# A change to a kernel

A Trainium2 kernel in Tile. Each change is traced through the code before it is run; then its result is given, and at the end why.

## The inputs

From the reference program:

~~~python
D_MODEL = 2048
BATCH = 1
SEQ = 256
DEPTH = 1
GRID_W = 64
CTX_LEN = 256
D_MIX = D_MODEL
HG_WIDTH = D_MIX // 2
HG_HEADS = 8
HG_DK = HG_WIDTH // HG_HEADS
HG_DV = HG_WIDTH // HG_HEADS
HG_CHUNK = 64
RG_WIDTH = D_MIX - HG_WIDTH
RG_BLOCKS = 8
RG_BW = RG_WIDTH // RG_BLOCKS
RG_CONV = 4
RG_C = 8.0
FFN_CONV = 3
D_FF = 11 * D_MODEL // 4
N_PROJ = 5 * HG_WIDTH + 2 * RG_WIDTH
EPS = 1e-6
kernel_name = "hybrid_hgrn2_rglru_dit_trunk"
_first_inputs = setup_inputs
_narrow_inputs = setup_inputs
~~~

The reference program's inputs, by name, type and shape:

~~~text
x: float32 [1, 256, 2048]
c: float32 [1, 2048]
ctx: float32 [1, 256, 2048]
c_ctx: float32 [2048]
w_mod: float32 [1, 2048, 12288]
b_mod: float32 [1, 12288]
norm_g: float32 [1, 4, 2048]
w_in: float32 [1, 2048, 7168]
hg_lower_bounds: float32 [1, 2, 1024]
hg_norm_g: float32 [1, 1024]
rg_conv_w: float32 [1, 4, 1024]
rg_conv_b: float32 [1, 1024]
rg_wa: float32 [1, 2, 8, 128, 128]
rg_ba: float32 [1, 2, 1024]
rg_wx: float32 [1, 2, 8, 128, 128]
rg_bx: float32 [1, 2, 1024]
rg_lambda: float32 [1, 2, 1024]
w_out: float32 [1, 2048, 2048]
ffn_w_up: float32 [1, 2048, 11264]
ffn_conv_w: float32 [1, 3, 11264]
ffn_conv_b: float32 [1, 11264]
ffn_w_down: float32 [1, 5632, 2048]
~~~

## The kernel

This version passes the check below. Parts that the changes do not touch are left out, as marked.

~~~python
from contextlib import ExitStack
import numpy as np
import concourse.bass as bass
import concourse.tile as tile
from concourse import mybir
from concourse._compat import with_exitstack
F32 = mybir.dt.float32
F32R = mybir.dt.float32r
U8 = mybir.dt.uint8
AF = mybir.ActivationFunctionType
OP = mybir.AluOpType
PSUM = bass.MemoryType.PSUM
D = 2048
KC = D // 128
T = 256
NH = 8
DFF = 11 * D // 4
NJ = DFF // 128
GW = 64
GR = T // GW
EPS = 1e-6
_SM = {}
# ... lines 23 to 27 left out
SMALL = _off
EARLY = [("rx", 0), ("rx", 1), ("rx", 2), ("zf", 0), ("zb", 0), ("v", 0)]
ORDER = [("q", 0), ("zf", 1), ("zb", 1), ("rx", 3), ("v", 1), ("q", 1),
# ... lines 31 to 37 left out
BASE = {"q": 0, "zf": 8, "zb": 16, "v": 24, "g": 32, "rx": 40, "rg": 48}
# ... lines 39 to 57 left out
):
    nc = tc.nc
    ctx.enter_context(tc.manual_schedule())
    pe, act, dve, pool = nc.tensor, nc.scalar, nc.vector, nc.gpsimd
    def sub(t, off, dims):
        return bass.AP(tensor=t.tensor, offset=t.offset + off, ap=[list(t.ap[0])] + dims)
    cp = ctx.enter_context(tc.tile_pool(name="cp", bufs=1))
    wp = ctx.enter_context(tc.tile_pool(name="wp", bufs=1))
    mp = ctx.enter_context(tc.tile_pool(name="mp", bufs=2))
    psm = ctx.enter_context(tc.tile_pool(name="psm", bufs=3, space=PSUM))
    psl = ctx.enter_context(tc.tile_pool(name="psl", bufs=2, space=PSUM))
    pss = ctx.enter_context(tc.tile_pool(name="pss", bufs=1, space=PSUM))
    psx = ctx.enter_context(tc.tile_pool(name="psx", bufs=1, space=PSUM))
    def mbank():
        return psm.tile([128, 512], F32, name="mb", tag="mb")
    def lbank():
        return psl.tile([128, 512], F32, name="lv", tag="lv")
    turn = {"s": 0}
    def sbank(which=None):
        if which is None:
            which = turn["s"] = 1 - turn["s"]
        return pss.tile([128, 512], F32, name="sd", tag=f"sd{which}")
    def xbank():
        return psx.tile([128, 512], F32, name="xb", tag="xb")
    sm = cp.tile([128, SMALL], F32, name="sm")
    nc.sync.dma_start(sm, small)
    def P(name, k=0, n=1):
        o = _SM[name] + k
        return sm[:, o:o + n]
    ident = cp.tile([128, 128], F32, name="ident")
    masks = cp.tile([128, 7, 128], U8, name="masks")
    sel = cp.tile([4, 2], F32, name="sel")
    ones = cp.tile([128, 1], F32, name="ones")
    dve.memset(ones, 1.0)
    entries = []
    gens = []
    halves = []
    fetched, ring = {}, {}
    state = {"next": 0, "split": 0, "fetch": 0}
    H = 1024
    LATER = object()
    BACK = ("rg_all", "mod2_all", "mod2_sum", "norms", "mix_gen", "transposes", "gate2", "second_norm", "gate_rows",
            "first_norm")
    RING = 3
    DEPTH = 4
    LEAD = 2
    def add_entry(**e):
        e["half0"] = len(halves)
        e["nh"] = e.get("nh", 2)
        halves.extend((len(entries), h) for h in range(e["nh"]))
        entries.append(e)
    def fetch(upto=None):
        while state["fetch"] < (upto or len(entries)):
            j = state["fetch"]
            if j >= RING:
                e = entries[j - RING]
                if state["next"] <= j - RING if e["nh"] == 0 else state["split"] < e["half0"] + e["nh"]:
                    return
            fetched[j] = wp.tile([128, D], F32, name="wf", tag="wf", bufs=RING)
            n = entries[j]["nh"] * H or D
            nc.sync.dma_start(fetched[j][:, :n], entries[j]["src"])
            state["fetch"] += 1
    def split_to(k, lo=dve):
        while state["split"] <= min(k, len(halves) - 1):
            j, h = halves[state["split"]]
            if j not in fetched:
                return
            wh = wp.tile([128, H], F32R, name="wh", tag="wh", bufs=DEPTH)
            wl = wp.tile([128, H], F32R, name="wl", tag="wl", bufs=DEPTH)
            w = fetched[j][:, h * H:(h + 1) * H]
            if entries[j].get("hi") == "dve":
                dve.tensor_copy(wh, w)
            else:
                act.activation(wh, w, AF.Copy)
            lo.tensor_tensor(wl, w, wh.bitcast(F32), op=OP.subtract)
            ring[state["split"]] = (wh, wl)
            state["split"] += 1
            fetch()
    def step(which=None):
        later = []
        for g in which or list(gens):
            try:
                if next(g) is LATER:
                    later.append(g)
            except StopIteration:
                gens.remove(g)
        for g in later:
            try:
                next(g)
            except StopIteration:
                gens.remove(g)
    def alive(*names):
        return [g for g in gens if g.__name__ in names]
    def drain():
        while gens:
            step()
    def run(upto):
        while state["next"] < upto:
            i = state["next"]
            e = entries[i]
            for name in e.get("after", ()):
                while alive(name):
                    step(alive(name))
            for c in range(e["nt"]):
                split_to(e["half0"] + c * e["nh"] // e["nt"] + LEAD)
                if "pre" in e:
                    e["pre"](c)
                step()
                e["mm"](c, (lambda h: ring[e["half0"] + h]) if e["nh"] else fetched[i])
            if e.get("done"):
                e["done"]()
            state["next"] += 1
            fetch()
    def run_group(n):
        i = state["next"]
        ps = [entries[i + b]["view"]() for b in range(n)]
        for kc in range(KC):
            for b in range(n):
                k = entries[i + b]["half0"]
                entries[i + b]["mmk"](ps[b], kc, lambda h: ring[k + h], kc)
        for b in range(n):
            entries[i + b]["done"]()
        state["next"] += n
    def tasks_after(gen):
        gens.insert(sum(g.__name__ not in BACK for g in gens), gen)
    def add_s1(src, h, n, after, view=None, hi="act", order=range(KC)):
        box = {}
        nt = n // 128
        per = KC // nt
        def start():
            box["ps"] = mbank()[:, :n] if view is None else view()
            return box["ps"]
        def mmk(ps, kc, get, i):
            wh, wl = get(kc // 8)
            w = slice(kc % 8 * 128, (kc % 8 + 1) * 128)
            hh, hl = h["hh"][:, kc, :n], h["hl"][:, kc, :n]
            pe.matmul(ps, wh[:, w], hh, start=(i == 0), stop=False)
            pe.matmul(ps, wh[:, w], hl, start=False, stop=False)
            pe.matmul(ps, wl[:, w], hh, start=False, stop=(i == KC - 1))
        def mm(c, get):
            if c == 0:
                start()
            for i in range(c * per, (c + 1) * per):
                mmk(box["ps"], order[i], get, i)
        def done():
            g = after(box["ps"])
            if g is not None:
                tasks_after(g)
        add_entry(src=src, nt=nt, mm=mm, mmk=mmk, view=start, done=done, hi=hi)
    pre = ExitStack()
    hp = tc.tile_pool(name="hp", bufs=1, side="right")
    hpool = hp.__enter__()
    h1 = {"hh": hpool.tile([128, KC, 512], F32R, name="hh"), "hl": hpool.tile([128, KC, 512], F32R, name="hl")}
    lp_ = tc.tile_pool(name="oyp", bufs=1)
    oyp = lp_.__enter__()
    oy = oyp.tile([128, KC, T], F32, name="oy")
    ot, yt = oy[:, :NH, :], oy[:, NH:, :]
    tp = pre.enter_context(tc.tile_pool(name="tp", bufs=1))
    xt = [oy.rearrange("p (k a) t -> p k (a t)", a=2), tp.tile([128, KC // 2, 512], F32, name="xt")]
    def xk(kc, n=1):
        h, k = divmod(kc, KC // 2)
        return xt[h][:, k:k + n, :] if n > 1 else xt[h][:, k, :]
    mod1 = {}
    def add_mod1(g, q, after, whole):
        rows = 2 if whole else 4
        def mm(c, get):
            if q == 0:
                mod1["ps"] = sbank(g // 4)
            ps = mod1["ps"][0:rows, :]
            for k in range(4):
                if whole:
                    pe.matmul(ps, cs[:, :, 4 * q + k], get[:, k * 512:(k + 1) * 512],
                              start=(q == 0 and k == 0), stop=(q == 3 and k == 3))
                    continue
                wh, wl = get(k // 2)
                cc = c4[:, 4 * q + k, :]
                s = slice(k % 2 * 512, (k % 2 + 1) * 512)
                pe.matmul(ps, cc, wh[:, s], start=(q == 0 and k == 0), stop=False)
                pe.matmul(ps, cc, wl[:, s], start=False, stop=(q == 3 and k == 3))
        def done():
            if q == 3:
                tasks_after(after(mod1["ps"], sel if rows == 4 else ident[0:2, 0:2]))
        add_entry(src=wmod[g, q], nt=1, nh=0 if whole else 2, mm=mm, done=done)
    s1 = cp.tile([128, 2, KC], F32, name="s1")
    sh1 = cp.tile([128, 2, KC], F32, name="sh1")
    def mod1_sums(ps, sel):
        n = sel.shape[0]
        sb = tp.tile([4, 512], F32, name="msb", tag="msb", bufs=2)[0:n, :]
        act.activation(sb, ps[0:n, :], AF.Copy)
        yield
        yield
        for j in range(4):
            pe.matmul(ps[:, 2 * j:2 * j + 2], sb[:, j * 128:(j + 1) * 128], sel, start=True, stop=True)
        yield
        return ps[:, 0:8].rearrange("p (j w) -> p w j", w=2)
    def mod1_shift(g):
        def gen(ps, sel):
            v = yield from mod1_sums(ps, sel)
            b = P("bm", 4 * g, 4)[:, None, :].to_broadcast([128, 2, 4])
            dve.tensor_tensor(sh1[:, :, 4 * g:4 * g + 4], v, b, op=OP.add)
        return gen
    def mod1_scale(g):
        def h1_gen(ps, sel):
            v = yield from mod1_sums(ps, sel)
            b = P("bm", 16 + 4 * g, 4)[:, None, :].to_broadcast([128, 2, 4])
            g0 = P("g", 4 * g, 4)[:, None, :].to_broadcast([128, 2, 4])
            d = s1[:, :, 4 * g:4 * g + 4]
            dve.tensor_tensor(d, v, b, op=OP.add)
            dve.scalar_tensor_tensor(d, d, 1.0, g0, op0=OP.add, op1=OP.mult)
            yield
            while not xdone:
                yield
            for kc in range(4 * g, 4 * g + 4):
                f = tp.tile([128, 512], F32, name="hf", tag="hf", bufs=2)
                for w in range(2):
                    t = slice(w * 256, (w + 1) * 256)
                    act.activation(h1["hh"][:, kc, t], xk(kc)[:, t], AF.Identity,
                                   bias=sh1[:, w, kc:kc + 1], scale=s1[:, w, kc:kc + 1])
                    (pool if 0 < g < 3 else dve).tensor_scalar(
                        f[:, t], xk(kc)[:, t], s1[:, w, kc:kc + 1], sh1[:, w, kc:kc + 1], op0=OP.mult, op1=OP.add)
                dve.tensor_tensor(h1["hl"][:, kc, :], f, h1["hh"][:, kc, :].bitcast(F32), op=OP.subtract)
                if kc % 2:
                    yield
        return h1_gen
    early = {}
    rgsrc, raws = {}, {}
    def add_early(g, third):
        def mm(c, get):
            wh, wl = get(0)
            b = 2 * third + c
            if g == 0:
                early[b] = (mbank, mbank, mbank, lbank, lbank, xbank)[b]()
            for k in range(4):
                kc = 4 * g + k
                w = slice(c * 512 + k * 128, c * 512 + (k + 1) * 128)
                pe.matmul(early[b], wh[:, w], h1["hh"][:, kc, :], start=(kc == 0), stop=False)
                pe.matmul(early[b], wh[:, w], h1["hl"][:, kc, :], start=False, stop=False)
                pe.matmul(early[b], wl[:, w], h1["hh"][:, kc, :], start=False, stop=(kc == KC - 1))
        def done():
            if g == 3:
                for b in range(2 * third, 2 * third + 2):
                    name, i = EARLY[b]
                    tasks_after(rx_raw(i, early[b]) if name == "rx" else raw(name, early[b]))
        add_entry(src=wearly[g, third], nt=2, nh=1, mm=mm, done=done, after=("h1_gen",))
    due = iter((15, 17, 19, 23, 25, 27, 29, 31, 32, 32, 32, 32))
    todo = [(g, third) for g in range(4) for third in range(3)]
    n = next(due)
    for i in range(32):
        g, q = divmod(i, 4)
        g, kind = divmod(g, 2)
        add_mod1(4 * kind + g, q, (mod1_shift, mod1_scale)[kind](g), i < 16)
        while todo and n == i + 1:
            add_early(*todo.pop(0))
            n = next(due, None)
    n_start = len(entries)
    afters = {
        "rx": lambda b, ps: rx_raw(b, ps), "rg": lambda b, ps: rgate_gen(b, ps), "zf": lambda h, ps: z_gen(h, 0, ps),
        "zb": lambda h, ps: z_gen(h, 1, ps), "v": lambda h, ps: v_gen(h, ps), "q": lambda h, ps: q_gen(h, ps),
        "g": lambda h, ps: g_gen(h, ps)}
    for i, (name, b) in enumerate(ORDER):
        add_s1(win[i], h1, 512 if name in ("rx", "zf", "zb", "v") else 256,
               lambda ps, name=name, b=b: afters[name](b, ps), hi="dve" if name == "rg" else "act")
    n_close = len(entries) - 2
    n_g = len(entries)
    mix = {}
    last = [0, 1, 2, 3, 4, 5, 8, 9, 10, 11, 12, 13, 14, 15, 6, 7]
    for n in range(KC):
        add_s1(wout[n], mix, 256, lambda ps, n=n: out_gen(n, ps), order=last if n == 0 else range(KC))
    n_out = len(entries)
    h2 = {}
    upbox = {}
    def up_view(j, half):
        def f():
            upbox[j, half] = (mbank, lbank)[half]()[:, :T + 2]
            return upbox[j, half]
        return f
    for j in range(NJ):
        add_s1(wup[j], h2, T + 2, lambda ps: None, view=up_view(j, 0))
        add_s1(wup[NJ + j], h2, T + 2, lambda ps, j=j: up_gen(j), view=up_view(j, 1))
    n_up = len(entries)
    dn = {}
    def down_mm(half, kc, tb, wh, wl, ns=(0, 1)):
        ah, al = dn[half * NJ + kc]
        t = slice(tb * 128, (tb + 1) * 128)
        for a, w, first, last in ((ah, wh, True, False), (ah, wl, False, False), (al, wh, False, True)):
            for n in ns:
                s = slice(n * 512, (n + 1) * 512)
                pe.matmul(dn["ps" + str(half)][tb * 2 + n], a[:, t], w[:, s],
                          start=(kc == 0 and first), stop=(kc == NJ - 1 and last))
    def add_down(half, u):
        def mm(c, get):
            kc = 2 * u + c
            if u == 0 and c == 0:
                dn["ps" + str(half)] = [lbank(), lbank(), sbank(), sbank()] if half == 0 else \
                    [xbank(), mbank(), mbank(), mbank()]
            last = u >= NJ // 2 - 2 and half == 1
            if not last:
                for tb in range(2):
                    down_mm(half, kc, tb, *get(c))
                dn.pop(half * NJ + kc)
            elif u == NJ // 2 - 2:
                dn["w", c] = get(c)
            else:
                for ns in (((0, 1),), ((0,), (1,)))[c]:
                    for k in range(4):
                        down_mm(half, NJ - 4 + k, c, *(dn["w", k] if k < 2 else get(k - 2)), ns)
                    for n in ns:
                        final(c, n)
        def pre(c):
            k = half * NJ + 2 * u + c + 2
            if k < 2 * NJ:
                act_split(k)
        def done():
            if u == NJ // 2 - 1:
                if half == 0:
                    tasks_after(down_gen())
        add_entry(src=wdn[half, u], nt=2, mm=mm, done=done, pre=pre)
    for half in range(2):
        for u in range(NJ // 2):
# ... lines 377 to 379 left out
    def load_x(q):
        nc.sync.dma_start(xk(4 * q, 4), xs[:, 4 * q:4 * q + 4, :])
    load_x(0)
    nc.sync.dma_start(ident, ident_d)
    mf32 = tp.tile([128, 7 * 128], F32, name="mf32")
    cs = cp.tile([128, 2, KC], F32, name="cs")
    c4 = cp.tile([128, KC, 4], F32R, name="c4")
    sg = tp.tile([128, 32], F32, name="csg")
    act.activation(sg, P("c", 0, 32), AF.Sigmoid)
    dve.tensor_tensor(cs.rearrange("p w k -> p (w k)"), sg, P("c", 0, 32), op=OP.mult)
    cv = cs.rearrange("p w k -> p k w")
    c4v = c4.rearrange("p k (w s) -> p k w s", s=2)
    act.activation(c4v[:, :, :, 0], cv, AF.Copy)
    dve.tensor_tensor(c4v[:, :, :, 1], cv, c4v[:, :, :, 0].bitcast(F32), op=OP.subtract)
    lb = cp.tile([128, 2 * NH], F32, name="lb")
    oml = cp.tile([128, 2 * NH], F32, name="oml")
    sp4, sp8 = P("c", 0, 16), P("c", 16, 16)
    def gate_consts():
        ss_ = tp.tile([128, 16], F32, name="lbs")
        se = tp.tile([128, 16], F32, name="lbe")
        sr = tp.tile([128, 16], F32, name="lbr")
        la = tp.tile([128, 16], F32, name="la")
        lu = tp.tile([128, 16], F32, name="lu")
        lz = tp.tile([128, 16], F32, name="lz")
        lp = tp.tile([128, 16], F32, name="lp")
        lam = P("lam", 0, 16)
        act.activation(la, lam, AF.Abs)
        act.activation(lu, la, AF.Sigmoid, scale=-1.0)
        dve.tensor_tensor(ss_, P("lb", 0, 16), P("lb", 0, 16), op=OP.subtract)
        yield
        act.activation(se, ss_, AF.Exp)
# ... lines 411 to 416 left out
        dve.tensor_tensor(se, se, sr, op=OP.mult)
        dve.tensor_tensor(lb, se, se, op=OP.subtract)
        dve.tensor_scalar(oml, lb, -1.0, 1.0, op0=OP.mult, op1=OP.add)
        yield
# ... lines 421 to 427 left out
        dve.tensor_scalar(la, lam, -1.0, 0.0, op0=OP.mult, op1=OP.max)
        dve.tensor_tensor(lp, lp, la, op=OP.add)
        dve.tensor_scalar(sp4, lp, 4.0, None, op0=OP.mult)
        dve.tensor_scalar(sp8, lp, -8.0, None, op0=OP.mult)
    dummy = cp.tile([128, 1], F32, name="dummy")
    def sqrt_table():
        act.activation(dummy, ones, AF.Sqrt)
    def rsqrt(dst, src, scale, t1, t2):
        dve.tensor_scalar(t1, src, scale, EPS, op0=OP.mult, op1=OP.add)
        act.activation(t2, t1, AF.Sqrt)
        dve.reciprocal(dst, t2)
        dve.tensor_tensor(t2, dst, dst, op=OP.mult)
        dve.scalar_tensor_tensor(t2, t2, -0.5, t1, op0=OP.mult, op1=OP.mult)
        dve.scalar_tensor_tensor(dst, t2, 1.5, dst, op0=OP.add, op1=OP.mult)
    rq = cp.tile([128, 3, 16], F32, name="rq")
    def token_sums(sqs, nb, bank=sbank):
        ps = bank()
        for b in range(nb):
            for i, sq in enumerate(sqs):
                pe.matmul(ps[:, b:b + 1], sq[:, b * 128:(b + 1) * 128], ones,
                          start=(i == 0), stop=(i == len(sqs) - 1))
        return ps[:, :nb]
    def spread(cols, nb, bank=sbank):
        ps = bank()
        for b in range(nb):
            pe.matmul(ps[:, b * 128:(b + 1) * 128], cols[:, b:b + 1].to_broadcast([128, 128]), ident,
                      start=True, stop=True)
        return ps[:, :nb * 128]
    xdone = []
    def first_norm():
        qs = tp.tile([128, 2, 512], F32, name="qs0")
        for q in range(4):
            if q < 3:
                load_x(q + 1)
            for i in range(4 * q, 4 * q + 4, 2):
                sq = tp.tile([128, 2, 512], F32, name="sq", tag="sq", bufs=2)
                act.activation(sq, xk(i, 2), AF.Square)
                if i:
                    dve.tensor_tensor(qs, qs, sq, op=OP.add)
                else:
                    dve.tensor_copy(qs, sq)
            yield
        dve.tensor_tensor(qs[:, 0, :], qs[:, 0, :], qs[:, 1, :], op=OP.add)
        nc.sync.dma_start(mf32, masks_d)
        yield
        yield
        sums = token_sums([qs[:, 0, :]], 4, lbank)
        yield
        c = rq[:, :, 0:4]
        rsqrt(c[:, 0, :], sums, 1.0 / D, c[:, 1, :], c[:, 2, :])
        yield
        pb = spread(c[:, 0, :], 4, lbank)
        yield
        rb0 = tp.tile([128, 512], F32, name="rb0")
        act.activation(rb0, pb, AF.Copy)
        for kc in range(KC):
            pool.tensor_tensor(xk(kc), xk(kc), rb0, op=OP.mult)
        xdone.append(1)
        yield from gate_consts()
    gens.append(first_norm())
    oyf = oy.rearrange("p k t -> p (k t)")
    def raw(name, ps):
        o = {"zf": 0, "zb": 512, "v": 1024}[name]
        act.activation(oyf[:, o:o + 512], ps, AF.Copy)
        raws[name] = oyf[:, o:o + 512]
        return
        yield
    fdone = set()
    def rx_raw(b, ps):
        if b < 7:
            o = {0: 8, 1: 6, 2: 14, 3: 12, 4: 6, 5: 14, 6: 6}[b] * T
            t = oyf[:, o:o + 512]
        else:
            while NH - 1 not in fdone:
                yield
            t = hq.tile([128, 2, 512], F32, name="f", tag="f", bufs=1)[:, 0, :]
        act.activation(raster(t[:, :T]), colmaj(ps[:, :T]), AF.Copy)
        act.activation(t[:, T:], ps[:, T:], AF.Copy)
        rgsrc[b] = t
    def raster(t):
        return t.rearrange("p (r w) -> p w r", r=GR)
    def colmaj(t):
        return t.rearrange("p (w r) -> p w r", r=GR)
    run(n_start)
    while alive("gen", "h1_gen", "raw", "rx_raw"):
        step()
    pool.tensor_copy(masks.rearrange("p l t -> p (l t)"), mf32)
    pre.close()
    gg1 = cp.tile([128, KC], F32, name="gg1")
    s2 = cp.tile([128, KC], F32, name="s2")
    sh2 = cp.tile([128, KC], F32, name="sh2")
    mod2 = {}
    def mod2_fetch(u):
        g, kc = divmod(u, KC)
        if 8 + g < 24 and u not in mod2:
            mod2[u] = mp.tile([128, 512], F32, name="wm", tag="wm", bufs=5)
            nc.sync.dma_start(mod2[u], wmod[8 + g, kc // 4][:, (kc % 4) * 512:(kc % 4 + 1) * 512])
    def mod2_acc(g, acc):
        for kc in range(KC):
            u = KC * g + kc
            for ahead in range(5):
                mod2_fetch(u + ahead)
            w = mod2.pop(u)
            cc = cs[:, 0, kc:kc + 1]
            if kc == 0:
                dve.tensor_scalar(acc, w, cc, None, op0=OP.mult)
            else:
                dve.scalar_tensor_tensor(acc, w, cc, acc, op0=OP.mult, op1=OP.add)
            yield
    def mod2_gen():
        for g in range(12):
            acc = mp.tile([128, 512], F32, name="macc", tag="macc", bufs=2)
            yield from mod2_acc(g, acc)
            gens.append(mod2_sum(g, acc))
    def mod2_sum(g, acc):
        yield
        yield
        yield
        ps = xbank()
        for j in range(4):
            pe.matmul(ps[:, j:j + 1], acc[:, j * 128:(j + 1) * 128], ones, start=True, stop=True)
        v = rq[:, g % 2, 8:12]
        act.activation(v, ps[:, 0:4], AF.Copy)
        yield
        kind, k0 = divmod(g, 4)
        k0 *= 4
        d = (gg1, sh2, s2)[kind][:, k0:k0 + 4]
        dve.tensor_tensor(d, v, P("bm", 32 + 4 * g, 4), op=OP.add)
        if kind == 0:
            dve.tensor_tensor(d, d, P("g", 16 + k0, 4), op=OP.mult)
        if kind == 2:
            dve.scalar_tensor_tensor(d, d, 1.0, P("g", 32 + k0, 4), op0=OP.add, op1=OP.mult)
    def mod2_all():
        g = mod2_gen()
        due = 0.0
        while True:
            i = state["next"]
            due += 1.25 if i < n_g - NH else 0.3 if i < n_g else 1.0
            while due >= 1:
                due -= 1
                try:
                    next(g)
                except StopIteration:
                    return
            yield
    ssq = cp.tile([128, 2 * NH], F32, name="ssq")
    hp2_cm = tc.tile_pool(name="hp2", bufs=1, side="right")
    hq = hp2_cm.__enter__()
    pc = hq.tile([128, 2, T], F32, name="pc")
    pool.memset(pc, 1.0)
    wgs = {}
    def wg_fetch(b):
        if b < NH:
            wgs[b] = hq.tile([128, 4, 128], F32, name="wg", tag="wg")
            nc.sync.dma_start(wgs[b], wgate[b])
    ydone = set()
    def rg_all():
        for b in range(NH):
            while b not in rgsrc:
                yield
            yield from rg_chain(b, rgsrc[b].rearrange("p (a t) -> p a t", a=2))
            ydone.add(b)
    def rg_chain(b, x):
        xh, xl, wh, wl = (hq.tile([128, 512], F32R, name=n, tag=n) for n in ("xh", "xl", "gh", "gl"))
        wg = wgs[b].rearrange("p a n -> p (a n)")
        act.activation(wh, wg, AF.Copy)
        pool.tensor_tensor(wl, wg, wh.bitcast(F32), op=OP.subtract)
        wg_fetch(b + 1)
        xc = hq.tile([128, 2, T], F32, name="xc", tag="xc")
# ... lines 597 to 603 left out
        dve.tensor_copy(xh, xf)
        pool.tensor_tensor(xl, xf, xh.bitcast(F32), op=OP.subtract)
        yield
        yield
        for d in range(2):
            k = 8 * d + b
            r, iv, th, t = (hq.tile([128, 512], F32, name=n, tag=n) for n in ("r", "iv", "th", "t"))
            for w, dst, bn in ((0, r, "ba"), (1, iv, "bx")):
                pg = sbank()
                c = slice((2 * d + w) * 128, (2 * d + w + 1) * 128)
                pe.matmul(pg, wh[:, c], xh, start=True, stop=False)
                pe.matmul(pg, wh[:, c], xl, start=False, stop=False)
                pe.matmul(pg, wl[:, c], xh, start=False, stop=True)
                act.activation(dst, pg, AF.Sigmoid, bias=P(bn, k))
            yield
            act.activation(th, r, AF.Tanh, scale=sp4[:, k:k + 1])
            act.activation(r, r, AF.Exp, scale=sp8[:, k:k + 1])
            pool.tensor_tensor(iv, iv, xf, op=OP.mult)
            yield
            pool.tensor_scalar(r, r, 0.5, 0.5, op0=OP.mult, op1=OP.add)
            yield
            dve.scalar_tensor_tensor(t, th, 1.0, r, op0=OP.add, op1=OP.mult)
            dve.scalar_tensor_tensor(r, t, 2.0, r, op0=OP.subtract, op1=OP.mult)
            dve.tensor_scalar(t, r, -2.0, -1.0, op0=OP.mult, op1=OP.add)
            yield
            act.activation(th, th, AF.Sqrt)
            pool.tensor_tensor(r, r, iv, op=OP.mult)
            yield
            dve.scalar_tensor_tensor(th, th, -2.0, r, op0=OP.mult, op1=OP.mult)
            if d == 0:
                dve.tensor_tensor_scan(r[:, T:], t[:, T:], th[:, T:], 0.0, op0=OP.mult, op1=OP.add)
                dve.tensor_tensor_scan(yt[:, b, :], t[:, :T], th[:, :T], r[:, 511:512], op0=OP.mult, op1=OP.add)
            else:
                dve.tensor_tensor_scan(r[:, ::-1], t[:, ::-1], th[:, ::-1], 0.0, op0=OP.mult, op1=OP.add)
            yield
        pool.tensor_tensor(yt[:, b, :], yt[:, b, :], r[:, :T], op=OP.add)
    def rgate_gen(b, ps):
        while b not in ydone:
            yield
        gl = cp.tile([128, T], F32, name="gl", tag="gl", bufs=1)
        act.activation(raster(gl), colmaj(ps), AF.Gelu_apprx_tanh)
        yield
        pool.tensor_tensor(yt[:, b, :], yt[:, b, :], gl, op=OP.mult)
    wg_fetch(0)
    gens.append(rg_all())
    gens.append(mod2_all())
    hd = {}
    def z_gen(h, d, ps):
        if d == 0:
            hd[h] = {"f": hq.tile([128, 2, 512], F32, name="f", tag="f", bufs=1) if h else
                     oyf[:, :1024].rearrange("p (a t) -> p a t", a=2),
                     "k": hq.tile([128, 2, 512], F32, name="k", tag="k", bufs=2)}
        f, k = hd[h]["f"], hd[h]["k"]
        act.activation(k[:, d, :], ps, AF.Sigmoid, scale=-1.0)
        act.activation(f[:, d, :], ps, AF.Sigmoid)
        yield
        o, l = oml[:, 8 * d + h:8 * d + h + 1], lb[:, 8 * d + h:8 * d + h + 1]
        dve.tensor_scalar(f[:, d, :], f[:, d, :], o, l, op0=OP.mult, op1=OP.add)
        dve.tensor_scalar(k[:, d, :], k[:, d, :], o, None, op0=OP.mult)
    def v_gen(h, ps):
        if h:
            vt = hq.tile([128, 512], F32, name="vt", tag="vt")
            act.activation(vt, ps, AF.Copy)
            yield
        else:
            vt = ps
        pt = xbank()
        for j in range(4):
            pe.transpose(pt[:, j * 128:(j + 1) * 128], vt[:, j * 128:(j + 1) * 128], ident)
        v = hq.tile([128, 4, 128], F32, name="v", tag="v", bufs=2)
        act.activation(v.rearrange("p a b -> p (a b)"), pt, AF.Copy)
        hd[h]["v"] = v
    gens.append(z_gen(0, 0, raws["zf"]))
    gens.append(z_gen(0, 1, raws["zb"]))
    gens.append(v_gen(0, raws["v"]))
    def q_gen(h, ps):
        while h and h - 1 in hd:
            yield
        q = hq.tile([128, T], F32, name="q", tag="q")
        act.activation(q, ps, AF.Silu)
        yield from tree(h, q)
    def tree(h, q):
        f, k, v = hd[h]["f"], hd[h]["k"], hd[h]["v"]
        qa = hq.tile([128, 2, T], F32, name="qa", tag="qa")
        ks = hq.tile([128, T], F32, name="ks", tag="kc", bufs=3)
        ad = hq.tile([128, 2, 128], F32, name="ad", tag="ad")
        dve.tensor_tensor(ks, k[:, 0, :T], k[:, 1, :T], op=OP.add)
        dve.tensor_tensor(qa, f[:, :, :T], q[:, None, :].to_broadcast([128, 2, T]), op=OP.mult)
        dve.tensor_tensor_scan(pc[:, 0, T - 2::-1], f[:, 0, 511:T:-1], ones.to_broadcast([128, T - 1]), 1.0,
                               op0=OP.mult, op1=OP.mult)
        dve.tensor_tensor_scan(pc[:, 1, 1:], f[:, 1, T:511], ones.to_broadcast([128, T - 1]), 1.0, op0=OP.mult, op1=OP.mult)
        pool.tensor_tensor(k[:, :, T:], k[:, :, T:], pc, op=OP.mult)
        yield
        yield
        bank = lbank()
        for b in range(2):
            s = slice(b * 128, (b + 1) * 128)
            pe.matmul(bank[:, s], ks[:, s], q[:, s], start=True, stop=True)
        tt, ts = f, 512
        kc, qc = {}, {}
        def join(i):
            dve.copy_predicated(ad, masks[:, i:i + 1, :].to_broadcast([128, 2, 128]), levs.pop(i))
        levs = {}
        for i in range(10):
            hh = 1 << i
            n = T // (2 * hh)
            if 1 < i < 9:
                if i % 2:
# ... lines 712 to 720 left out
            if i == 3:
                act.activation(ad.rearrange("p a b -> p (a b)"), first, AF.Copy)
            elif i % 2 and i > 3:
                join(i - 4)
                join(i - 3)
            if i < 7:
                kv = sub(k, 0, [[2 * hh, n], [512 + hh, 2], [1, hh]])
                qv = sub(qa, hh, [[2 * hh, n], [T - hh, 2], [1, hh]])
                kc[i] = hq.tile([128, T], F32, name="kc", tag="kc", bufs=3)
                qc[i] = hq.tile([128, T], F32, name="qc", tag="qc", bufs=3)
# ... lines 731 to 733 left out
                if i == 3:
                    join(0)
                pool.tensor_tensor(kv, kv, sub(tt, 1, [[2, n], [ts - 1, 2], [0, hh]]), op=OP.mult)
                dve.tensor_tensor(qv, qv, sub(tt, 0, [[2, n], [ts + 1, 2], [0, hh]]), op=OP.mult)
                tn = hq.tile([128, 2, n], F32, name=f"tn{i}", tag=f"tn{i % 2}")
# ... lines 739 to 774 left out
    def head_norm(h0, n):
        s = slice(2 * h0, 2 * (h0 + n))
        rsqrt(rso[:, s], ssq[:, s], 1.0 / 128, rq[:, 0, s], rq[:, 1, s])
    rso = cp.tile([128, 2 * NH], F32, name="rso")
    def g_gen(h, ps):
        sg = cp.tile([128, T], F32, name="gl", tag="gl", bufs=1)
        act.activation(sg, ps, AF.Silu)
        while h not in normed:
            yield
        dve.scalar_tensor_tensor(ot[:, h, :], ot[:, h, :], P("hg", h), sg, op0=OP.mult, op1=OP.mult)
        pb = spread(rso[:, 2 * h:2 * h + 2], 2)
        dve.tensor_tensor(ot[:, h, :], ot[:, h, :], pb, op=OP.mult)
    normed, hdone = set(), set()
    def norms():
        while NH - 2 not in hdone:
            yield
        yield
        head_norm(0, NH - 1)
        normed.update(range(NH - 1))
        while NH - 1 not in hdone:
            yield
        yield
        head_norm(NH - 1, 1)
        normed.add(NH - 1)
    gens.append(norms())
    run(n_close)
# ... lines 801 to 803 left out
    mix_cm = tc.tile_pool(name="mixp", bufs=1)
    mixp = mix_cm.__enter__()
    mix["hh"] = mixp.tile([128, KC, T], F32R, name="mh")
    mix["hl"] = mixp.tile([128, KC, T], F32R, name="ml")
    def mix_split(k):
        a, b = (raster, colmaj) if k < NH else ((lambda x: x), (lambda x: x))
        hi, lo, v = a(mix["hh"][:, k, :]), a(mix["hl"][:, k, :]), b(oy[:, k, :])
        act.activation(hi, v, AF.Copy)
        (pool if k % 3 == 1 else dve).tensor_tensor(lo, v, hi.bitcast(F32), op=OP.subtract)
    def mix_gen():
        for k in (0, 1, 2, 3, 4, 5, 8, 9, 10, 11, 12, 13, 14, 15):
            mix_split(k)
            if k % 4 == 3:
                yield
    gens.append(mix_gen())
    run(n_g)
    while alive("g_gen", "mix_gen"):
        step()
# ... lines 822 to 824 left out
    def transposes():
        for tb in range(2):
            for q in range(4):
                pt = sbank()
                for j in range(4):
                    pe.transpose(pt[:, j * 128:(j + 1) * 128], x1[:, 4 * q + j, tb * 128:(tb + 1) * 128], ident)
                act.activation(x1t[:, tb, q * 512:(q + 1) * 512], pt, AF.Copy)
                yield
    def act_split(k):
        kc = k % NJ
        ah, al = (ap_.tile([128, T], F32R, name=n, tag=n, bufs=4) for n in ("ah", "al"))
        act.activation(ah, actt[:, kc, :], AF.Copy)
        dve.tensor_tensor(al, actt[:, kc, :], ah.bitcast(F32), op=OP.subtract)
        dn[k] = (ah, al)
    def up_gen(j):
        while not normed2:
            yield
        t = upp.tile([128, 2, T], F32, name="ut", tag="ut", bufs=2)
        u = mp.tile([128, 512], F32, name="macc", tag="macc", bufs=2).rearrange("p (w t) -> p w t", w=2)
        b = upp.tile([128, 2, 2], F32, name="ub", tag="ub", bufs=2)
# ... lines 845 to 861 left out
        act.activation(t[:, 0, :], t[:, 0, :], AF.Gelu_apprx_tanh)
        pool.tensor_tensor(actt[:, j, :], t[:, 0, :], t[:, 1, :], op=OP.mult)
    xq = ctx.enter_context(tc.tile_pool(name="xq", bufs=1, side="right"))
    h2_cm = tc.tile_pool(name="h2p", bufs=1, side="right")
    h2p = h2_cm.__enter__()
    x1 = xq.tile([128, KC, T], F32, name="x1")
    nc.sync.dma_start(x1, xr)
    op_cm = tc.tile_pool(name="op", bufs=1, side="right")
    opp = op_cm.__enter__()
    mg = oy
    sacc = opp.tile([128, T], F32, name="sacc")
    sqs = {}
    def out_gen(n, ps):
        sqs[n] = opp.tile([128, T], F32, name="sqm", tag="sqm", bufs=2) if n else sacc
        act.activation(sqs[n], ps, AF.Square)
        if 0 < n < KC - 1:
            pool.tensor_tensor(sacc, sacc, sqs[n], op=OP.add)
        if n < KC - 1:
            act.activation(mg[:, n, :], ps, AF.Identity, scale=gg1[:, n:n + 1])
        else:
            sqs["last"] = ps
        return
        yield
    run(n_out - 1)
    fws = masks.rearrange("p l t -> p (l t)").bitcast(F32)[:, :2 * NJ]
    pool.tensor_tensor(fws, P("fw", 0, 2 * NJ), P("fw", 2 * NJ, 2 * NJ), op=OP.add)
    pool.tensor_tensor(fws, fws, P("fw", 4 * NJ, 2 * NJ), op=OP.add)
    pool.tensor_scalar(fws, fws, -1.0, None, op0=OP.mult)
    h2["hh"] = h2p.tile([128, KC, T + 2], F32R, name="h2h")
    h2["hl"] = h2p.tile([128, KC, T + 2], F32R, name="h2l")
    v = sh2[:, :, None].to_broadcast([128, KC, 2])
    act.activation(h2["hh"][:, :, T:], v, AF.Copy)
    dve.tensor_tensor(h2["hl"][:, :, T:], v, h2["hh"][:, :, T:].bitcast(F32), op=OP.subtract)
    run(n_out)
    split_to(entries[n_out + 2]["half0"] - 2)
    sqrt_table()
    drain()
    rb = opp.tile([128, T], F32, name="rb2")
    c = rq[:, :, 0:2]
    rsqrt(c[:, 0, :], token_sums([sacc, sqs[KC - 1]], 2), 1.0 / D, c[:, 1, :], c[:, 2, :])
    pb = spread(c[:, 0, :], 2)
    def residual(eng, ks, r=rb):
        s = slice(ks[0], ks[-1] + 1)
        eng.tensor_tensor(mg[:, s, :], mg[:, s, :], r[:, None, :].to_broadcast([128, len(ks), T]), op=OP.mult)
        eng.tensor_tensor(x1[:, s, :], x1[:, s, :], mg[:, s, :], op=OP.add)
    def scaled(ks):
        for n in ks:
            act.activation(h2["hh"][:, n, :T], x1[:, n, :], AF.Identity, scale=s2[:, n:n + 1])
            dve.scalar_tensor_tensor(h2["hl"][:, n, :T], x1[:, n, :], s2[:, n:n + 1],
                                     h2["hh"][:, n, :T].bitcast(F32), op0=OP.mult, op1=OP.subtract)
    residual(dve, range(0, 1), pb)
    act.activation(rb, pb, AF.Copy)
    residual(pool, range(10, 13))
    residual(dve, range(1, 2))
    scaled(range(0, 1))
# ... lines 917 to 920 left out
    scaled(range(2, 3))
    split_to(entries[n_out + 2]["half0"] - 1, lo=pool)
    residual(pool, range(13, 16))
    residual(dve, range(5, 7))
    scaled(range(3, 5))
    residual(dve, range(7, 10))
    scaled(range(5, 16))
    for ks in (range(0, 4), range(4, 8), range(8, 12), range(12, 16)):
        s = slice(ks[0], ks[-1] + 1)
        act.activation(mg[:, s, :], x1[:, s, :], AF.Square)
        if ks[0]:
            pool.tensor_tensor(mg[:, 0:4, :], mg[:, 0:4, :], mg[:, s, :], op=OP.add)
        if ks[0] == 4:
            split_to(entries[n_out + 2]["half0"] + 0)
    qs = mp.tile([128, 512], F32, name="macc", tag="macc", bufs=2)
    pool.tensor_tensor(qs, mg[:, 0:2, :].rearrange("p k t -> p (k t)"), mg[:, 2:4, :].rearrange("p k t -> p (k t)"),
                       op=OP.add)
    normed2 = []
    def second_norm():
        yield
        yield
        yield
        c = rq[:, :, 2:4]
        rsqrt(c[:, 0, :], token_sums([qs[:, :T], qs[:, T:]], 2), 1.0 / D, c[:, 1, :], c[:, 2, :])
        yield
        act.activation(rb2, spread(c[:, 0, :], 2), AF.Copy)
        normed2.append(1)
    gens.append(second_norm())
    run_group(2)
    rb2 = cp.tile([128, T], F32, name="gl", tag="gl", bufs=1)
# ... lines 951 to 953 left out
    ap_ = ctx.enter_context(tc.tile_pool(name="ap", bufs=1, reuse_waits="tile"))
    x1t = ap_.tile([128, 2, D], F32, name="x1t")
    actt = ap_.tile([128, NJ, T], F32, name="actt")
    x1f = x1.rearrange("p k t -> p (k t)")
    gacc = x1f[:, :D]
    up_cm = tc.tile_pool(name="upp", bufs=1, reuse_waits="tile")
# ... lines 960 to 963 left out
    def gate2():
        due = 0.0
        for g in range(4):
            for _ in mod2_acc(12 + g, gacc[:, g * 512:(g + 1) * 512]):
                due += 2.0
                while due >= 1:
                    due -= 1
                    yield
    gens.append(gate2())
# ... lines 973 to 979 left out
    dp = ctx.enter_context(tc.tile_pool(name="dp", bufs=1, reuse_waits="tile"))
    gt = dp.tile([128, D], F32, name="gt")
    yg = dp.tile([128, 2, D], F32, name="yg")
    gr = yg[:, 1, :]
    st, base = rso[:, 0:8], rso[:, 8:10]
    def gate_rows():
        nc.sync.dma_start(gt, rows[0:1, :].to_broadcast([128, D]))
        nc.sync.dma_start(gr, rows[1:2, :].to_broadcast([128, D]))
        yield
        for n in range(4):
            s = slice(n * 512, (n + 1) * 512)
            ps = mbank()
            pe.matmul(ps, ones.to_broadcast([128, 128]), gacc[:, s], start=True, stop=True)
            dve.tensor_tensor(gt[:, s], ps, gt[:, s], op=OP.add)
            dve.scalar_tensor_tensor(gt[:, s], gt[:, s], -0.5, gr[:, s], op0=OP.mult, op1=OP.mult)
            yield
    def square(half, tb, n):
        sq = dp.tile([128, 512], F32, name="sqd", tag="sqd", bufs=2)
        k = tb * 4 + half * 2 + n
        act.activation(sq, dn["ps" + str(half)][tb * 2 + n], AF.Square, accum_out=st[:, k:k + 1])
    def gated(half, tb, n):
        s = slice(half * 1024 + n * 512, half * 1024 + (n + 1) * 512)
        dve.tensor_tensor(yg[:, tb, s], dn["ps" + str(half)][tb * 2 + n], gt[:, s], op=OP.mult)
    def down_gen():
        for i in range(4):
            gated(0, *divmod(i, 2))
            yield
            square(0, *divmod(i, 2))
        yield
        for tb in range(2):
            a = base[:, tb:tb + 1]
            dve.tensor_scalar(a, st[:, 4 * tb:4 * tb + 1], 1.0 / D, EPS, op0=OP.mult, op1=OP.add)
            dve.scalar_tensor_tensor(a, st[:, 4 * tb + 1:4 * tb + 2], 1.0 / D, a, op0=OP.mult, op1=OP.add)
    def final(tb, n):
        k = slice(4 + tb, 5 + tb)
        t, r, e, a = rq[:, 0, k], rq[:, 1, k], rq[:, 2, k], base[:, tb:tb + 1]
        if n == 0:
            square(1, tb, 0)
# ... lines 1018 to 1025 left out
        dve.tensor_scalar(e, r, r, t, op0=OP.mult, op1=OP.mult)
        dve.scalar_tensor_tensor(r, e, 3.0, r, op0=OP.subtract, op1=OP.mult)
        for n in (3, 0, 1, 2):
            s = slice(n * 512, (n + 1) * 512)
            if n == 3:
                act.activation(yg[:, tb, s], yg[:, tb, s], AF.Identity, scale=r)
                pool.tensor_tensor(yg[:, tb, s], yg[:, tb, s], x1t[:, tb, s], op=OP.add)
            else:
                dve.scalar_tensor_tensor(yg[:, tb, s], yg[:, tb, s], r, x1t[:, tb, s],
                                         op0=OP.mult, op1=OP.add)
# ... lines 1036 to 1039 left out
    gens.append(gate_rows())
    run(len(entries))
    drain()
def _cols(a):
    a = np.asarray(a)
    return a.reshape(-1, 128).T
def _blocks(w):
    k, n = w.shape
    return w.reshape(k // 128, 128, n // 128, 128).transpose(2, 1, 0, 3).reshape(n // 128, 128, k)
def _layout(i):
# ... lines 1050 to 1059 left out
    wg = np.stack([i["rg_wa"][0], i["rg_wx"][0]], axis=1)
    wgate = wg.transpose(2, 3, 0, 1, 4).reshape(NH, 128, 4, 128)
    t = np.arange(128)
    xor = t[:, None] ^ t[None, :]
# ... lines 1064 to 1075 left out
_INS = ["small", "xs", "xr", "rows", "wmod", "wearly", "win", "wout", "wup", "wdn", "wgate", "ident", "masks", "sel"]
def kernel(**inputs):
# ... lines 1078 to 1081 left out
    laid = _layout({k: np.asarray(v) for k, v in inputs.items()})
    nc = _bacc.Bacc("TRN2", target_bir_lowering=False, num_devices=1)
    arrays, args = {}, []
    for name in _INS:
        a = np.ascontiguousarray(laid[name])
        arrays[f"in_{name}_dram"] = a
        args.append(nc.dram_tensor(f"in_{name}_dram", a.shape, _mybir.dt.from_np(a.dtype), kind="ExternalInput").ap())
    args.append(nc.dram_tensor("out_0_dram", (T, D), _mybir.dt.float32, kind="ExternalOutput").ap())
# ... lines 1090 to 1094 left out
~~~

## The check

Each version is built for the chip and then run in the instruction-level simulator with its race detector on. The run must end, and the outputs must be finite and agree with the reference within bounds. A version can fail by a data race, a semaphore race, a deadlock, NaN or inf, wrong values, a read of memory that it has not written, or a refusal by the build. The simulator fills memory that was never written with NaN and refuses most reads of bytes that still belong to an earlier tile. Tile gives a tile its slot at its first write; tiles of one tag take their slots in the order in which the code first writes them, while other ready work may be reordered; a deadlock over slots is found when the kernel is built.

## Change 1, to the kernel above

~~~diff
--- before.py
+++ after.py
@@ -93,6 +93,7 @@
     gens = []
     halves = []
     fetched, ring = {}, {}
+    xdone = []
     state = {"next": 0, "split": 0, "fetch": 0}
     H = 1024
     LATER = object()
@@ -100,7 +101,7 @@
             "first_norm")
     RING = 3
     DEPTH = 4
-    LEAD = 2
+    LEAD, LEAD0 = 2, 4
     def add_entry(**e):
         e["half0"] = len(halves)
         e["nh"] = e.get("nh", 2)
@@ -122,14 +123,15 @@
             j, h = halves[state["split"]]
             if j not in fetched:
                 return
-            wh = wp.tile([128, H], F32R, name="wh", tag="wh", bufs=DEPTH)
-            wl = wp.tile([128, H], F32R, name="wl", tag="wl", bufs=DEPTH)
+            p, x, n = (tp, "x", 1) if state["split"] < s_start and state["split"] % 5 == 4 else (wp, "", DEPTH)
+            wh = p.tile([128, H], F32R, name="wh" + x, tag="wh" + x, bufs=n)
+            wl = p.tile([128, H], F32R, name="wl" + x, tag="wl" + x, bufs=n)
             w = fetched[j][:, h * H:(h + 1) * H]
             if entries[j].get("hi") == "dve":
                 dve.tensor_copy(wh, w)
             else:
                 act.activation(wh, w, AF.Copy)
-            lo.tensor_tensor(wl, w, wh.bitcast(F32), op=OP.subtract)
+            (pool if state["split"] < s_start and False else lo).tensor_tensor(wl, w, wh.bitcast(F32), op=OP.subtract)
             ring[state["split"]] = (wh, wl)
             state["split"] += 1
             fetch()
@@ -159,7 +161,8 @@
                 while alive(name):
                     step(alive(name))
             for c in range(e["nt"]):
-                split_to(e["half0"] + c * e["nh"] // e["nt"] + LEAD)
+                k = e["half0"] + c * e["nh"] // e["nt"]
+                split_to(max(k + LEAD, min(k + LEAD0, s_start - 1)))
                 if "pre" in e:
                     e["pre"](c)
                 step()
@@ -246,6 +249,8 @@
         act.activation(sb, ps[0:n, :], AF.Copy)
         yield
         yield
+        yield
+        yield
         for j in range(4):
             pe.matmul(ps[:, 2 * j:2 * j + 2], sb[:, j * 128:(j + 1) * 128], sel, start=True, stop=True)
         yield
@@ -309,7 +314,7 @@
         while todo and n == i + 1:
             add_early(*todo.pop(0))
             n = next(due, None)
-    n_start = len(entries)
+    n_start, s_start = len(entries), len(halves)
     afters = {
         "rx": lambda b, ps: rx_raw(b, ps), "rg": lambda b, ps: rgate_gen(b, ps), "zf": lambda h, ps: z_gen(h, 0, ps),
         "zb": lambda h, ps: z_gen(h, 1, ps), "v": lambda h, ps: v_gen(h, ps), "q": lambda h, ps: q_gen(h, ps),
@@ -453,7 +458,6 @@
             pe.matmul(ps[:, b * 128:(b + 1) * 128], cols[:, b:b + 1].to_broadcast([128, 128]), ident,
                       start=True, stop=True)
         return ps[:, :nb * 128]
-    xdone = []
     def first_norm():
         qs = tp.tile([128, 2, 512], F32, name="qs0")
         for q in range(4):
@@ -546,7 +550,7 @@
         ps = xbank()
         for j in range(4):
             pe.matmul(ps[:, j:j + 1], acc[:, j * 128:(j + 1) * 128], ones, start=True, stop=True)
-        v = rq[:, g % 2, 8:12]
+        v = rq[:, 2, 8 + g % 2 * 4:12 + g % 2 * 4]
         act.activation(v, ps[:, 0:4], AF.Copy)
         yield
         kind, k0 = divmod(g, 4)
@@ -562,7 +566,7 @@
         due = 0.0
         while True:
             i = state["next"]
-            due += 1.25 if i < n_g - NH else 0.3 if i < n_g else 1.0
+            due += 1.1 if i < n_start + 20 else 1.4 if i < n_g - NH else 0.3 if i < n_g else 1.0
             while due >= 1:
                 due -= 1
                 try:
~~~

### Trace

1. The diff, hunk by hunk.
 - `xdone = []` moves up. No buffer changes.
 - `LEAD0 = 4` is added.
 - `split_to` puts halves below `s_start` with index % 5 == 4 into new `tp` tags `whx`/`wlx` (one slot each, [128,1024] F32R). The `pool if ... and False else lo` always yields `lo`.
 - `run` splits to `max(k + LEAD, min(k + LEAD0, s_start - 1))`.
 - `mod1_sums` gains two yields between the copy to `msb` and the matmuls into `ps[:, 0:8]`. The banks are `sd0`/`sd1`.
 - `s_start = len(halves)`.
 - `mod2_sum` stages in `rq[:, 2, 8:12]` or `rq[:, 2, 12:16]`.
 - The `mod2_all` rates change.

2. Names. `tp`, `s_start` and `xdone` are closure variables. The first call of `split_to` is in `run(n_start)`, after all three are bound. After `pre.close()` every half has index >= `s_start`, so `tp` is not touched again. The inner `n` and `x` in `split_to` are local.

3. Do five live halves fit?
 - A window k..k+4 holds exactly one index ≡ 4 mod 5. That one sits in `whx`, and the other four fill DEPTH = 4.
 - First trip: halves 0-3 go to `wp` and 4 to `tp`. Half 5 reuses half 0's slot and half 9 reuses half 4's.
 - A mod1 entry with `nh=2` at k reads k and k+1. The next entry at k+2 splits k+5 and k+6, reusing k and k+1, whose matmuls are already written.
 - An early entry has `k = half0` for both trips.
 - Last trip: k = s_start-1 splits to s_start+1, so at most three halves are live.
 The count holds throughout.

4. Fetches. `fetch` lets entry j in once entry j-3 is split, or once `state["next"]` has passed it when `nh` is 0. With next = i, entries i..i+2 are therefore fetched, and each entry has its own halves at its matmul. `split_to` returns at `if j not in fetched`, so a longer lead cannot index a missing tile.

5. Space, since `tp` grows by 8192 bytes per partition.
 - `wp`: 24576 + 32768 = 57344. `mp`: seven 2048s = 14336. `hp`: 65536. `oy`: 16384.
 - `tp` printed: 16384 + 4096 + 4096 + 3584 + 128 + 4096 + 8192 + 2048 + 448 = 43072, plus 8192 = 51264.
 - `cp` without `sm`: about 3808.
 - The sum is 208672, against about 208 KiB: the Trainium skill's SBUF page gives 224 KiB less 16 KiB of scratch. That leaves about 4,100 bytes, or about 1,000 columns for `sm`.
 - The printed uses of `P` come to some 500 columns (`fw` alone 264). `SMALL` is set in lines left out, and part of `gate_consts` is left out too. The sum is tight but fits on the printed lines.

6. Yields: steps of the shift task of group 0. Entry 3 ends it, so the copy is at entry 4 and the matmuls come on the fifth `next`, in `step()` of entry 8. The read `dve.tensor_tensor(sh1..., v, b)` comes at entry 9. But entry 8 has q = 0 and calls `sbank(0)`, whose `sd0` has one slot. Its first matmul is thus written before the last read of the old tile; before the change that read fell at entry 7. Can the old sums be overwritten? The new tile gets its slot at its first write, only after all accessors of the old one. The DVE read needs only the small matmuls, issued earlier on PE. It does not need entry 8, so this wait ends.

7. The scale task of group 0 ends with entry 7. Its small matmuls are at entry 12 and the read `dve.tensor_tensor(d, v, b)` at entry 13. Entry 12 opens `sd1` anew, so the same inversion appears, with more around it.
 - `fetched[15]` is issued after entry 12 and takes entry 12's `wf` slot, so it needs entry 12's matmuls.
 - At entry 13 `split_to` precedes `step()`. It writes half 0's `act.activation(wh, w, AF.Copy)` and the DVE subtraction into `wl`, both needing `fetched[15]`.
 - Then comes the read of `v` on DVE.
 If DVE were held to the written order, there is a cycle: `wl` waits on the DMA, the DMA on entry 12, entry 12 on `sd1`, and `sd1` on the read behind `wl`.

8. Is that cycle forced? By the stated rule only first writes of one tag keep code order, and other ready work may be reordered. The read of `v` has its inputs (small matmuls, `sm`) and takes no contested slot: `s1` is already a lone `cp` tile. It is ready while `wl` is not, so it may go first. It frees `sd1`, then entry 12 runs, then the DMA, then `wl`. No data dependence closes the loop. The danger stays if `manual_schedule` pins each engine to written order, which the printed lines do not settle.

9. Later groups.
 - Shift 1 ends at entry 11. Early entry 15 gives two steps, its read is at entry 16, and `sd0` reopens at entry 17.
 - Scale 1 ends at entry 16 and is drained by `after=("h1_gen",)` at entry 18, before `sd1` reopens at entry 23.
 - Shift 2 is read at entry 27 and `sd0` reopens at entry 28. Scale 2 is drained at entry 29.
 - Shift 3 finishes at entry 38, before scale 3 is drained.
 So `sh1` is always written before `h1_gen` uses it: for group 0, entry 9 against entry 14. At most two `msb` tiles are live, matching `bufs=2`.

10. Can the forced drain spin for ever on `while not xdone`? `first_norm` appends to `xdone` on its tenth `next`, at entry 9. The first drain is at entry 15. That loop ends.

11. `rq` is [128,3,16], so 12:16 is in bounds. Plane 2 is otherwise used in columns 0:4 and 4:6 in the printed code. `head_norm` writes planes 0 and 1, so the new place avoids its columns 8:16. Consecutive g use different halves, and the next use of the same half is 32 `next` calls later.

12. Rates. Fifty win entries give about 150 steps. At 1.1 and then 1.4 that yields some 170 `next` calls before the last eight, as 1.25 did. `gg1` needs 64 and `sh2` 128. `s2` is used after `drain()`. Order holds.

13. Forecast. The ring, tags, `rq` columns and task order close. The riskiest access is the reopening of `sd1` at entry 12, ahead of the written read at entry 13. It closes if `dve.tensor_tensor(d, v, b, op=OP.add)` may pass the unready `wl`, as the stated rule allows. A build deadlock is the main alternative, then a space refusal. A pass is expected, with limited confidence.

Verdict before the run: it passes the check (chance of passing: 60 in 100).

### Result

The version deadlocked.

~~~text
DeadlockException: Deadlock detected!
Tile sd_297 (needed by I-298, InstMatmult from kernel.py::232) is waiting for a slot of tag 'sd1' of pool 'pss' (bufs=1); all of that tag's slots are held by sd_178.
Tile wf_302 (needed by I-303, InstDMACopy from kernel.py::119) is waiting for a slot of tag 'wf' (without tag= or offset=, a tile's tag is its name) of pool 'wp' (bufs=3); all of that tag's slots are held by wf_265, wf_276, wf_286.
If the tiles on a line above must be live at the same time, raise bufs= for their tag or give some of them another tag.
  line 1094, in kernel: with _tile.TileContext(nc) as tc:
~~~

## Trying a fix

Step 7 found it: sd_297 is the `sd1` tile opened at entry 12, sd_178 the old one awaiting its read, and wf_302 is `fetched[15]`. Step 6's `sd0` has the same inversion. Dropping the older yield after the small matmuls puts both reads before reopening and keeps both added yields.

~~~diff
--- before.py
+++ after.py
@@ -254,5 +254,4 @@
         for j in range(4):
             pe.matmul(ps[:, 2 * j:2 * j + 2], sb[:, j * 128:(j + 1) * 128], sel, start=True, stop=True)
-        yield
         return ps[:, 0:8].rearrange("p (j w) -> p w j", w=2)
     def mod1_shift(g):
~~~

A group that ends with entry d is now read on its fifth `next`, at the latest in `step()` of entry d + 5, before that entry's `mm` can reopen the bank. Entry 12 thus reads before `fetched[15]` exists. The ring of halves and the two `msb` slots still close in written order. The risks left are the unseen size of `SMALL` and a left-out use of `rq` columns 8:16 in plane 2, so a pass is likely. Chance of passing: 85 in 100.

The patched version passed the check.

The pass confirms that writing both reads before their bank reopens lets the build finish, with both added `yield`s kept. The patched version was not run on a chip. It cures the fault and gives up the step between the small matmuls and the DVE read. No other printed place needs the same mend. The size of `SMALL` is still unseen, but this check accepted the space.

## Why change 1 failed

The deciding rule is that DVE keeps its written order here. `ctx.enter_context(tc.manual_schedule())` points to it, and the deadlock and the pass both fit it, though the message does not name the DVE pair. Before the change, two yields ahead of the small matmuls put the read of `v` at entry 11, one entry before `sd1` reopened and before any half was split.

On a chip. The build stops while the instructions are being ordered, so no program exists and nothing reaches a chip.

The trace in hindsight. Step 7 wrote down the exact cycle, and its entry numbers recount correctly. Step 8 dismissed it: "It is ready while `wl` is not, so it may go first." That assumed that DVE work is reordered in this kernel. `ctx.enter_context(tc.manual_schedule())` stands in the printed code, and step 8 named it but left it unsettled, although it decides the case. Step 13 repeats the error by resting the pass on that reordering.

Step 6 reached a right result for `sd0`: its late read at entry 9 follows no split, since halves begin at entry 15, which is not yet fetched. Step 3's ring count holds, and the longer lead is not the cause: with `LEAD = 2`, entry 13 would split half 0 too. The patched version keeps the longer lead and passes.

To carry over. When a generator's read of a one-slot PSUM tile is delayed in a kernel under `tc.manual_schedule()`, recount whether the read is still written before the tile's next use. If it is not, follow each instruction written ahead of it on its engine back to the slots it waits for.
